# A change to a kernel

A Trainium2 kernel in raw Bass. Each change is traced through the code before it is run; then its result is given, and at the end why.

## The inputs

From the reference program:

~~~python
D_MODEL = 2048
BATCH = 1
SEQ = 256
DEPTH = 1
CHUNK = 64
N_MIXERS = 4
CONV_KERNEL = 31
LN_EPS = 1e-5
RWKV_HEAD_DIM = 64
RWKV_HEADS = D_MODEL // RWKV_HEAD_DIM
DECAY_LORA = 96
AAA_LORA = 96
GATE_LORA = 256
GN_EPS = 64e-5
SHORT_KERNEL = 3
FOX_HEAD_DIM = 128
FOX_HEADS = D_MODEL // FOX_HEAD_DIM
Q_BLOCK = 128
D_FF = 4 * D_MODEL
RMS_EPS = 1e-6
HEAD_DIM = 128
N_GDN_HEADS = 8
N_MOBA_HEADS = 8
GDN_WIDTH = N_GDN_HEADS * HEAD_DIM
MOBA_WIDTH = N_MOBA_HEADS * HEAD_DIM
MIX_WIDTH = GDN_WIDTH + MOBA_WIDTH
IN_PROJ_WIDTH = 4 * GDN_WIDTH + 2 * N_GDN_HEADS + 3 * MOBA_WIDTH
GDN_CONV = 4
GDN_CHUNK = 64
MOBA_BLOCK = 256
MOBA_TOPK = 3
MOBA_Q_CHUNK = 64
REL_BUCKETS = 32
REL_MAX_DIST = 128
MEM_LEN = 256
N_XATTN_HEADS = 4
XATTN_WIDTH = N_XATTN_HEADS * HEAD_DIM
D_FF_2 = 5632
FFN_CONV = 3
EPS = 1e-6
NEG = -1e30
_drawn_inputs = setup_inputs
def setup_inputs(seed=0):
    out = dict(first_inputs(seed))
    for name, value in second_inputs(seed + 1).items():
        if name != "x":
            out[name + "_2"] = value
    return out
def setup_inputs(seed=0):
    import zlib
    import numpy as np
    out = dict(_drawn_inputs(seed))
    spreads = {}
    factors = {'norm1_g': 3.925,
     'norm2_g': 2.963,
     'cc_b_in': 3.185,
     'cc_ln_g': 3.297,
     'cc_ln_b': 3.362,
     'mix_norm_g_2': 3.254,
     'gdn_norm_g_2': 8.0,
     'moba_norm_g_2': 4.376,
     'xattn_norm_g_2': 8.0,
     'mem_norm_g_2': 8.0,
     'ffn_norm_g_2': 12.363,
     'ffn_conv_b_2': 18.167,
     'final_norm_g_2': 7.895}
    for name, (base, spread) in spreads.items():
        noise = np.random.default_rng([zlib.crc32(name.encode()), seed]).standard_normal(out[name].shape)
        drawn = base * np.exp(spread * noise) if base else spread * noise
        out[name] = __import__('jax').numpy.asarray(drawn.astype(out[name].dtype))
    for name, factor in factors.items():
        out[name] = (out[name] * factor).astype(out[name].dtype)
    return out
~~~

## The kernel

This version passes the check below. Parts that the changes do not touch are left out, as marked.

~~~python
from contextlib import ExitStack
import numpy as np
import concourse.bass as bass
from concourse import mybir
F32 = mybir.dt.float32
F32R = mybir.dt.float32r
ALU = mybir.AluOpType
ACT = mybir.ActivationFunctionType
AX = mybir.AxisListType
P = 128
T = 256
TT = T // P
D = 2048
KT = D // P
COLS = 512
CT = COLS // P
PAIR = COLS // 2
PT = PAIR // P
# ... lines 19 to 27 left out
NM = 8
# ... lines 29 to 32 left out
NEG = -1e30
# ... lines 34 to 46 left out
BIAS_W = 384
# ... lines 48 to 64 left out
def bucket_rows():
    distance = 255 - np.arange(BIAS_W)
    hot = (rel_buckets(np.maximum(distance, 0))[None, :] == np.arange(BUCKETS)[:, None]).astype(np.float32)
    neg = np.where(distance >= 0, 0, NEG).astype(np.float32)
# ... lines 69 to 75 left out
    at, n = {}, 0
    for name, tiles in VECTORS:
        at[name] = n
        n += tiles
    for name, tiles, taps in FILTERS:
        at[name] = n
# ... lines 82 to 84 left out
class Signal:
    def __init__(self, handle, step=1):
        self.handle, self.step, self.count, self.values, self.rehearsing = handle, step, 0, {}, True
    def mark(self, *key):
        self.count += self.step
        if key:
            self.values[key] = self.count
        return self.handle, self.step
    def note(self, *key):
        self.values[key] = self.count
    def at(self, *key):
        if self.rehearsing:
            return self.handle, self.values.get(key, 1)
        return self.handle, self.values[key]
    def last(self):
        return self.handle, self.count
# ... lines 101 to 106 left out
        before = self.holder.get(i)
        self.holder[i], self.place[key] = key, i
        return self.buffers[i], self.given.get(before, [])
    def at(self, *key):
        return self.buffers[self.place.get(key, 0)]
    def give(self, key, *signals):
        self.given[key] = [s.last() for s in signals]
class Threads:
    def __init__(self):
        self.live = []
    def start(self, work):
        self.live.append(work)
# ... lines 119 to 122 left out
    def finish(self):
        while self.live:
            self.step()
def idle(n):
    for _ in range(n):
        yield
def after(n, work):
    yield from idle(n)
    yield from work
# ... lines 132 to 143 left out
    order = [("up", 0)]
# ... lines 145 to 147 left out
class Kernel:
    def __init__(self, nc, stack, dram):
        self.nc, self.stack, self.dram = nc, stack, dram
        self.signals = []
        self.pe_done, self.act_done, self.dve_done, self.pool_done = (
            self.new_signal(n) for n in ("pe_done", "act_done", "dve_done", "pool_done"))
# ... lines 154 to 158 left out
        self.bias_stored, self.x_stored = self.new_signal("bias_stored", 16), self.new_signal("x_stored", 16)
# ... lines 160 to 165 left out
    def new_signal(self, name, step=1):
# ... lines 167 to 174 left out
    def m(self, name):
        return self.mask[:, MASKS.index(name), :]
    def buffers(self):
# ... lines 178 to 193 left out
        self.row = {norm: rows[:, i % 2, :] for i, norm in enumerate(NORMS)}
# ... lines 195 to 197 left out
        self.eps = self.sbuf("epsilons", [P, 3])
# ... lines 199 to 208 left out
            self.mean, self.mem_col = sb("mean", [P, T]), sb("mem_column", [P, TT])
            self.conv_operand = Operand(self.mem.lo, sb("conv_lo", [P, KT, T], F32R))
        first, second = (b.rearrange("p k t -> p (k t)") for b in self.tmp_buf)
        self.hot, self.neg, self.rel = first[0:BUCKETS, 0:BIAS_W], second[0:NM, 0:BIAS_W], second[0:BUCKETS, COLS:COLS + NM]
# ... lines 213 to 260 left out
        self.pe_beside, self.act_beside, self.dve_beside, self.pool_beside = (Threads() for _ in range(4))
    def plan(self):
        d = self.dram
        self.parts, self.slots, self.on_pool = [], {}, []
        def product(key, name, col, pool, k0=0, n=D):
            first = len(self.parts)
# ... lines 267 to 270 left out
        for b in range(D // PAIR):
            first = len(self.parts)
# ... lines 273 to 309 left out
def spread_row(row, n):
    return row.unsqueeze(1).broadcast_to([P, n, T])
# ... lines 312 to 326 left out
    for n, part in enumerate(parts):
        sp.dma_start(k.w_raw[i % RAW][:, :, n * width:(n + 1) * width], part).then_inc(*k.w_landed[i % RAW].mark(i))
def act_hi(k, act, i):
    if i >= k.n_slots or i < k.n_plain:
        return
    act.wait_ge(*k.w_landed[i % RAW].at(i))
    if i >= k.n_plain + SPLIT:
        act.wait_ge(*k.pe_done.at("used", i - SPLIT))
    act.activation(k.w_hi[i % SPLIT], k.w_raw[i % RAW], ACT.Copy).then_inc(*k.act_done.mark("w_hi", i))
def dve_lo(k, dve, i):
    if i >= k.n_slots or i < k.n_plain or k.on_pool[i]:
        return
    dve.wait_ge(*k.act_done.at("w_hi", i))
    dve.tensor_tensor(k.w_lo[i % SPLIT], k.w_raw[i % RAW], k.w_hi[i % SPLIT].bitcast(F32), ALU.subtract).then_inc(
        *k.dve_done.mark("w_lo", i))
def pool_lo(k, pool, i):
# ... lines 343 to 345 left out
    pool.tensor_tensor(k.w_lo[i % SPLIT], k.w_raw[i % RAW], k.w_hi[i % SPLIT].bitcast(F32), ALU.subtract).then_inc(
        *k.pool_done.mark("w_lo", i))
def pe_product(k, pe, key, x, ready, tokens_out=False, k_tiles=range(KT), held=None, opening=True, closing=True,
# ... lines 349 to 355 left out
    for s, i in enumerate(k.slots[key]):
        hi, lo = k.w_hi[i % SPLIT], k.w_lo[i % SPLIT]
        pe.wait_ge(*k.lo_done(i))
        for part in range(TT if tokens_out else CT):
            for kk in range(SLOT_K):
# ... lines 361 to 373 left out
                for j, (stationary, moving) in enumerate(triples):
                    first = opening and n_k == 0 and j == 0
# ... lines 376 to 381 left out
def pe_plain_product(k, pe, key, x, ready, tokens_out=False):
# ... lines 383 to 385 left out
    for s, i in enumerate(k.slots[key]):
        w = k.w_raw[i % RAW]
        pe.wait_ge(*k.w_landed[i % RAW].at(i))
        for part in range(TT if tokens_out else CT):
            for kk in range(SLOT_K):
# ... lines 391 to 394 left out
                first, final = kt == 0, kt == KT - 1
# ... lines 396 to 405 left out
def act_product(k, act, key, evict=None):
    for i in k.slots[key]:
        if evict and i == k.slots[key][-1]:
            evict()
        act_hi(k, act, i + SPLIT)
        k.act_beside.step()
def dve_product(k, dve, key, evict=None):
    for i in k.slots[key]:
        if evict and i == k.slots[key][-1]:
            evict()
        dve_lo(k, dve, i + SPLIT)
        k.dve_beside.step()
# ... lines 418 to 421 left out
def act_part(k, act, x, g, n, src, made, name):
    act.wait_ge(*made)
    act.activation(x.hi[:, g * CT:g * CT + n, :], src, ACT.Copy).then_inc(*k.act_done.mark("hi", name, g))
def dve_part(k, dve, x, g, n, src, name):
    hi = x.hi[:, g * CT:g * CT + n, :]
    dve.wait_ge(*k.act_done.at("hi", name, g))
    dve.tensor_tensor(x.lo[:, g * CT:g * CT + n, :], src, hi.bitcast(F32), ALU.subtract).then_inc(
        *k.dve_done.mark("lo", name, g))
def act_squares(k, act, name, g, src, made, gain=None):
# ... lines 431 to 434 left out
    if gain is None:
        act.activation(sq, src, ACT.Square).then_inc(*k.act_done.mark("squares", name, g))
    else:
        for t in range(CT):
            done = act.activation(sq[:, t, :], src[:, t, :], ACT.Square, scale=k.col(gain, g * CT + t))
        done.then_inc(*k.act_done.mark("squares", name, g))
def dve_squares(k, dve, name, g, which=0, before=None):
    tiles = k.sq.at(name, g).rearrange("p k t -> p t k")
    out = k.sum_sq[:, which, :]
    dve.wait_ge(*k.act_done.at("squares", name, g))
    if g == 0:
        if before:
            dve.wait_ge(*k.pe_done.at("total", before))
        dve.tensor_reduce(out, tiles, AX.X, ALU.add).then_inc(*k.dve_done.mark("sums", name, g))
        k.sq.give((name, g), k.dve_done)
    else:
        dve.wait_ge(*k.dve_done.last())
        dve.tensor_reduce(k.partial, tiles, AX.X, ALU.add).then_inc(*k.dve_done.mark())
        k.sq.give((name, g), k.dve_done)
        dve.wait_ge(*k.dve_done.last())
        dve.tensor_tensor(out, out, k.partial, ALU.add).then_inc(*k.dve_done.mark("sums", name, g))
def pe_total(k, pe, norm, sums, n=1):
    bank, free = k.bank.take("total", norm)
# ... lines 458 to 460 left out
    pe.matmul(bank[:, 0:n * T], k.m("ones"), k.sum_sq[:, 0:n, :].rearrange("p n t -> p (n t)"), start=True, stop=True).then_inc(
        *k.pe_done.mark("total", norm))
def act_row(k, act, norm, row_free):
    act.wait_ge(*k.pe_done.at("total", norm))
    if row_free:
        act.wait_ge(*k.dve_done.at("applied", row_free))
    act.activation(k.row[norm], k.bank.at("total", norm)[:, 0:T], ACT.Sqrt, bias=k.eps[:, 0:1], scale=1.0 / D).then_inc(
        *k.act_done.mark("root", norm))
    k.bank.give(("total", norm), k.act_done)
def dve_row(k, dve, norm):
    dve.wait_ge(*k.act_done.at("root", norm))
    dve.reciprocal(k.row[norm], k.row[norm]).then_inc(*k.dve_done.mark("row", norm))
def dve_norm_group(k, dve, norm, src, gain, g, out):
    dve.wait_ge(*k.dve_done.at("row", norm))
    for t in range(CT):
        done = dve.scalar_tensor_tensor(out=out[:, t, :], in0=src[:, t, :], scalar=k.col(gain, g * CT + t), in1=k.row[norm],
                                        op0=ALU.mult, op1=ALU.mult)
    done.then_inc(*k.dve_done.mark("group", norm, g))
# ... lines 479 to 493 left out
def dve_times_row(k, dve, norm, out, psum, *key):
    dve.wait_ge(*k.dve_done.at("row", norm))
    dve.tensor_tensor(out, by_tile(psum), spread_row(k.row[norm], out.shape[1]), ALU.mult).then_inc(*k.dve_done.mark(*key))
    k.dve_done.note("applied", norm)
def dve_residual(k, dve, key, b, acc, before, bias=None):
# ... lines 499 to 504 left out
        done = dve.tensor_tensor(x, x, y, ALU.add)
# ... lines 506 to 509 left out
    done.then_inc(*k.dve_done.mark("added", *key))
    k.acc.give((acc,), k.dve_done)
def dve_prepare(k, dve, norm, b, gain, x, target_free):
# ... lines 513 to 515 left out
    dve.wait_ge(*k.dve_done.last())
    for t in range(CT):
        done = dve.tensor_scalar(tmp[:, t, :], k.x[:, b * CT + t, :], gain(b * CT + t), None, ALU.mult)
# ... lines 519 to 533 left out
def sp_conformer(k, sp):
# ... lines 535 to 546 left out
    for g in range(CT):
        sp_load(k, sp, RAW + g)
        tiles = slice(g * CT, (g + 1) * CT)
        sp.dma_start(k.mem_in[:, tiles, :], d["mem"][tiles].rearrange("k p t -> p k t")).then_inc(*k.mem_landed[g].mark(0))
def pool_conformer(k, pool):
    for i, v in enumerate([1e-6, 1e-5, 128e-6]):
        pool.memset(k.eps[:, i:i + 1], v).then_inc(*k.pool_done.mark("eps"))
    for buf in k.glu_buf:
        pool.memset(buf[:, :, 0:CONV_K - 1], 0.0).then_inc(*k.pool_done.mark("glu padded"))
def pe_sum_of_squares(k, pe, norm, n_before):
    yield from idle(n_before)
    bank, free = k.bank.take("total", norm)
# ... lines 559 to 576 stand in the diff
        pe.wait_ge(*k.dve_done.at("row", "mem_norm"))
        for t in range(TT):
            done = pe.transpose(bank[:, cut(t)], k.row["mem_norm"][:, cut(t)], k.m("identity"))
# ... lines 580 to 586 stand in the diff
        pe.wait_ge(*k.landed["more masks"].at(0))
        pe.wait_ge(*k.landed["one_hot"].at(0))
        pe.wait_ge(*k.landed["rel_bias"].at(0))
        pe.matmul(bank[0:NM, 0:BIAS_W], k.rel, k.hot, start=True, stop=True).then_inc(*k.pe_done.mark("bias rows"))
        yield
    def add_to_mean(b):
        bank = k.bank.at("mean")
        pe.wait_ge(*k.dve_done.at("u", b))
        for t in range(b * PT, (b + 1) * PT):
            done = pe.matmul(bank[:, 0:T], k.m("ones"), k.u[:, t, :], start=t == 0, stop=t == KT - 1)
        if b == D // PAIR - 1:
            done.then_inc(*k.pe_done.mark("mean"))
# ... lines 599 to 605 stand in the diff
        pe_plain_product(k, pe, ("cc_in", b), k.normed, lambda g: [k.dve_done.at("normed", g)])
        if b == 3:
            bank, free = k.bank.take("mean")
            for f in free:
                pe.wait_ge(*f)
        if b >= 3:
            add_to_mean(b - 3)
    def sums_of_layer_norm():
        for b in range(D // PAIR - 3, D // PAIR):
# ... lines 615 to 629 stand in the diff
    k.pe_beside.start(sums_of_layer_norm())
    pe_plain_product(k, pe, ("values",), k.mem_scaled, lambda g: [], tokens_out=True)
    k.pe_beside.finish()
    for b in range(CT):
        pe_product(k, pe, ("cc_out", b), k.conv_operand, operand_ready(k, "conv_out"), every=PT)
def act_conformer(k, act):
    d = k.dram
    act.dma_start(k.cols[:, 0:COL["cc_dw"]], d["feature_columns"][:, 0:COL["cc_dw"]]).then_inc(*k.landed["columns"].mark(0))
    act.dma_start(k.mask[:, 0:2], d["masks"][:, 0:2]).then_inc(*k.landed["masks"].mark(0))
    act.dma_start(k.cols[:, COL["cc_dw"]:], d["feature_columns"][:, COL["cc_dw"]:]).then_inc(*k.landed["filters"].mark(0))
    act.dma_start(k.hot, d["bucket_one_hot"]).then_inc(*k.landed["one_hot"].mark(0))
    act.dma_start(k.neg, d["bucket_neg"]).then_inc(*k.landed["bias_neg"].mark(0))
# ... lines 642 to 645 left out
    def scale(norm, gain, g, src, out, landed):
        act.wait_ge(*landed)
        for t in range(g * CT, (g + 1) * CT):
            done = act.activation(out[:, t, :], src[:, t, :], ACT.Copy, scale=k.col(gain, t))
        done.then_inc(*k.act_done.mark("scaled", norm, g))
    def square(norm, g, src):
        part = slice(g * CT, (g + 1) * CT)
        act.activation(k.squares[:, part, :], src[:, part, :], ACT.Square).then_inc(*k.act_done.mark("squares", norm, g))
    def root(norm):
        act.wait_ge(*k.pe_done.at("total", norm))
        act.activation(k.row[norm], k.bank.at("total", norm)[:, 0:T], ACT.Sqrt, bias=k.eps[:, 0:1], scale=1.0 / D).then_inc(
            *k.act_done.mark("root", norm))
        k.bank.give(("total", norm), k.act_done)
    for g in range(CT):
        scale("norm1", "norm1_g", g, k.x, k.normed, k.x_landed[g].at(0))
    for g in range(CT):
        square("norm1", g, k.x)
    act.wait_ge(*k.pool_done.at("eps"))
    root("norm1")
    for g in range(CT):
# ... lines 666 to 673 stand in the diff
        k.bank.give(("mem column",), k.act_done)
        yield
    def gates(b):
        g = k.gate.at(b)
        if b == 0:
            act.wait_ge(*k.dve_done.at("gate times row"))
        else:
            g, free = k.gate.take(b)
            for f in free:
                act.wait_ge(*f)
            act.wait_ge(*k.pe_done.at("cc_in", b))
        psum = k.acc.at(("cc_in", b))
        for t in range(PT):
            src = psum[:, t * T:(t + 1) * T] if b else g[:, t, :]
            done = act.activation(g[:, t, :], src, ACT.Sigmoid, bias=k.col("cc_b_in", KT + b * PT + t))
        done.then_inc(*k.act_done.mark("gate", b))
    for b in range(D // PAIR):
        act_product(k, act, ("cc_in", b), lambda: gates(b))
        if b == 0:
# ... lines 693 to 699 stand in the diff
        act.wait_ge(*k.act_done.at("mem column"))
        for t in range(TT):
# ... lines 702 to 727 stand in the diff
            done = act.activation(k.u[:, n, :], k.u[:, n, :], ACT.Silu, scale=k.col("cc_ln_g", n), bias=k.col("cc_ln_b", n))
# ... lines 729 to 734 stand in the diff
    if x is not None:
        act_prepare(k, act, norm, b, x, target_free)
    k.act_beside.start(after(1, act_squares_of_x(k, act, norm, b, k.dve_done.at("added", *key))))
def dve_conformer(k, dve):
# ... lines 739 to 744 stand in the diff
        hg = k.normed[:, g * CT:(g + 1) * CT, :]
        dve.wait_ge(*k.pe_done.at("used", 2 * g + 1))
        dve.tensor_tensor(hg, hg, spread_row(k.row["norm1"], CT), ALU.mult).then_inc(*k.dve_done.mark("normed", g))
    def bias_rows():
        dve.wait_ge(*k.pe_done.at("bias rows"))
# ... lines 750 to 755 stand in the diff
        dve.wait_ge(*k.dve_done.at("glu", b))
        for j in range(CONV_K):
            for t in range(PT):
                n = b * PT + t
                out, tap, w = k.u[:, n, :], src[:, t, j:j + T], k.col("cc_dw", n * CONV_K + j)
                if j == 0:
                    dve.tensor_scalar(out, tap, w, k.col("cc_dw_b", n), ALU.mult, ALU.add).then_inc(*k.dve_done.mark("tap", t, b, j))
                else:
                    dve.wait_ge(*k.dve_done.at("tap", t, b, j - 1))
                    dve.scalar_tensor_tensor(out=out, in0=tap, scalar=w, in1=out, op0=ALU.mult, op1=ALU.add).then_inc(
# ... lines 766 to 768 left out
        k.dve_done.note("u", b)
        k.glu.give((b,), k.dve_done)
    def first_block():
# ... lines 772 to 774 left out
        dve.tensor_tensor(g, by_tile(psum[:, 0:PAIR * PT]), spread_row(k.row["norm1"], PT), ALU.mult).then_inc(
# ... lines 776 to 779 left out
        dve.tensor_tensor(val, by_tile(psum[:, PAIR * PT:]), spread_row(k.row["norm1"], PT), ALU.mult).then_inc(
# ... lines 781 to 783 left out
        dve.wait_ge(*k.dve_done.last())
        dve.wait_ge(*k.act_done.at("gate", 0))
        for t in range(PT):
            done = dve.scalar_tensor_tensor(out=val[:, t, :], in0=val[:, t, :], scalar=k.col("cc_b_in", t), in1=g[:, t, :],
                                            op0=ALU.add, op1=ALU.mult)
# ... lines 789 to 792 left out
    def glu(b):
        if b == 0:
            first_block()
        else:
            psum = k.acc.at(("cc_in", b))
            out, free = k.glu.take(b)
            for f in free:
                dve.wait_ge(*f)
            dve.wait_ge(*k.act_done.at("gate", b))
            for t in range(PT):
                done = dve.scalar_tensor_tensor(
                    out=out[:, t, CONV_K - 1:], in0=psum[:, (PT + t) * T:(PT + t + 1) * T], scalar=k.col("cc_b_in", b * PT + t),
                    in1=k.gate.at(b)[:, t, :], op0=ALU.add, op1=ALU.mult)
            done.then_inc(*k.dve_done.mark("glu", b))
# ... lines 807 to 815 stand in the diff
        dve_times_row(k, dve, "mem_norm", k.mem_k, k.acc.at(("keys",)), "keys")
        k.acc.give((("keys",),), k.dve_done)
    for b in range(D // PAIR):
# ... lines 819 to 851 stand in the diff
        before = [k.act_done.at("squares", "norm1", b), k.x_landed[b].at(0)]
        dve_residual(k, dve, ("cc_out", b), b, ("cc_out", b), before, "cc_b_out")
        dve_prepare(k, dve, "norm2", b, lambda n: k.col("norm2_g", n), k.h, None)
        k.dve_beside.start(after(1, dve_squares_of_x(k, dve, "norm2", b, 0, "mem_norm")))
    for b in range(CT):
        dve_product(k, dve, ("cc_out", b), lambda: add(b))
def pe_mlp(k, pe):
    for kind, c in up_down(N_MLP):
        if kind == "up":
            for b in range(MLP_CHUNK // COLS):
                if c == 0 and b == 0:
                    k.pe_beside.start(after(3, pe_total_beside(k, pe, "norm2")))
# ... lines 864 to 877 left out
def act_mlp(k, act):
    def relu_squared(c, b):
        r = k.tmp.at("w1", c, b)
        for n, f in enumerate((ACT.Relu, ACT.Square)):
            act.wait_ge(*(k.act_done.last() if n else k.dve_done.at("scaled", "w1", c, b)))
            act.activation(r, r, f).then_inc(*k.act_done.mark())
        act.wait_ge(*(k.pe_done.at("w2", c - 2, CT - 1) if c >= 2 else k.pe_done.at("cc_out", CT - 1)))
# ... lines 885 to 900 left out
def dve_mlp(k, dve):
    def scale(c, b):
        r, free = k.tmp.take("w1", c, b)
        for f in free:
            dve.wait_ge(*f)
        dve.wait_ge(*k.pe_done.at("w1", c, b))
        dve_times_row(k, dve, "norm2", r, k.acc.at(("w1", c, b)), "scaled", "w1", c, b)
        k.acc.give((("w1", c, b),), k.dve_done)
        dve_part(k, dve, k.mlp_mid[c % 2], b, CT, r, ("hidden", c))
        k.tmp.give(("w1", c, b), k.dve_done)
    def add(c, b):
        before = [k.dve_done.at("added", "w2", c - 1, b)] if c else [k.act_done.at("squares", "norm2", b)]
# ... lines 913 to 931 left out
def pe_two_norms(k, pe):
    bank, free = k.bank.take("total", "mix_norm")
# ... lines 934 to 937 left out
    pe.matmul(bank, k.m("ones"), k.sum_sq.rearrange("p n t -> p (n t)"), start=True, stop=True).then_inc(
        *k.pe_done.mark("total", "mix_norm"))
    yield
def act_two_norms(k, act):
    r1, r2 = k.row["final1"], k.row["mix_norm"]
    act.wait_ge(*k.pe_done.at("total", "mix_norm"))
    act.wait_ge(*k.dve_done.at("applied", "layer_norm"))
    act.activation(r1, k.bank.at("total", "mix_norm")[:, 0:T], ACT.Sqrt, bias=k.eps[:, 0:1], scale=1.0 / D).then_inc(
        *k.act_done.mark("root", "final1"))
    act.wait_ge(*k.dve_done.at("mean of scaled squares"))
    act.activation(r2, r2, ACT.Sqrt, bias=k.eps[:, 0:1], scale=1.0 / D).then_inc(*k.act_done.mark("root", "mix_norm"))
    yield
def dve_two_norms(k, dve):
    r1, r2 = k.row["final1"], k.row["mix_norm"]
    dve_row(k, dve, "final1")
    dve.wait_ge(*k.dve_done.last())
    dve.tensor_tensor(r2, k.bank.at("total", "mix_norm")[:, T:2 * T], r1, ALU.mult).then_inc(*k.dve_done.mark())
    k.bank.give(("total", "mix_norm"), k.dve_done)
    dve.wait_ge(*k.dve_done.last())
    dve.tensor_tensor(r2, r2, r1, ALU.mult).then_inc(*k.dve_done.mark("mean of scaled squares"))
    dve.wait_ge(*k.act_done.at("root", "mix_norm"))
    dve.reciprocal(r2, r2).then_inc(*k.dve_done.mark())
    dve.wait_ge(*k.dve_done.last())
    dve.tensor_tensor(r2, r2, r1, ALU.mult).then_inc(*k.dve_done.mark("row", "mix_norm"))
    yield
    for g in range(CT):
        xg = k.x[:, g * CT:(g + 1) * CT, :]
        dve.wait_ge(*k.act_done.at("squares", "mix_norm", g))
        dve.wait_ge(*k.act_done.at("squares", "final1", g))
        dve_norm_group(k, dve, "final1", xg, "final_g", g, xg)
        yield
def pe_gates(k, pe):
    yield from idle(3)
    bank, free = k.bank.take("token column")
    for f in free:
        pe.wait_ge(*f)
    pe.wait_ge(*k.dve_done.at("row", "mix_norm"))
    for t in range(TT):
        done = pe.transpose(bank[:, cut(t)], k.row["mix_norm"][:, cut(t)], k.m("identity"))
# ... lines 977 to 979 left out
    bank, free = k.bank.take("b and a")
# ... lines 981 to 994 left out
    bank, free = k.bank.take("sums of g")
# ... lines 996 to 1000 left out
        done = pe.matmul(bank[:, (TT + t) * NG:(TT + t + 1) * NG], k.m("same_chunk"), k.g[:, t, :], start=True, stop=True)
    done.then_inc(*k.pe_done.mark("sums of g"))
    yield
def act_gates(k, act):
    yield from idle(2)
    act.wait_ge(*k.landed["w_ba"].at(0))
    act.activation(k.w_ba_hi, k.w_ba, ACT.Copy).then_inc(*k.act_done.mark("w_ba_hi"))
# ... lines 1008 to 1010 left out
    act.activation(k.token_col, columns, ACT.Copy).then_inc(*k.act_done.mark("token column"))
# ... lines 1012 to 1017 left out
    for t in range(TT):
        act.activation(k.ba[:, t, :], k.bank.at("b and a")[:, t * n:(t + 1) * n], ACT.Copy, scale=k.token_col[:, t:t + 1]).then_inc(
            *k.act_done.mark("b and a"))
    k.bank.give(("b and a",), k.act_done)
    act.wait_ge(*k.act_done.last())
    act.activation(k.beta, k.ba[:, :, 0:NG], ACT.Exp, scale=-1.0).then_inc(*k.act_done.mark("beta exp"))
    ab = k.small[:, 1]
    act.wait_ge(*k.dve_done.at("a plus bias"))
    act.activation(ab, k.small[:, 0], ACT.Abs).then_inc(*k.act_done.mark())
    act.wait_ge(*k.act_done.last())
    act.activation(ab, ab, ACT.Exp, scale=-1.0).then_inc(*k.act_done.mark())
    act.wait_ge(*k.act_done.last())
    act.activation(ab, ab, ACT.Ln, bias=k.m("ones")[:, 0:1]).then_inc(*k.act_done.mark("softplus log"))
# ... lines 1031 to 1038 left out
def dve_gates(k, dve):
    yield from idle(2)
    dve.wait_ge(*k.act_done.at("w_ba_hi"))
    dve.tensor_tensor(k.w_ba_lo, k.w_ba, k.w_ba_hi.bitcast(F32), ALU.subtract).then_inc(*k.dve_done.mark("w_ba_lo"))
# ... lines 1043 to 1049 left out
    dve.tensor_tensor(e, k.ba[:, :, NG:2 * NG], wide(k.dt_bias), ALU.add).then_inc(*k.dve_done.mark("a plus bias"))
    dve.wait_ge(*k.act_done.at("beta exp"))
    dve.tensor_scalar(k.beta, k.beta, 1.0, None, ALU.add).then_inc(*k.dve_done.mark())
    dve.wait_ge(*k.dve_done.last())
    dve.reciprocal(k.beta, k.beta).then_inc(*k.dve_done.mark("beta"))
    dve.wait_ge(*k.act_done.at("softplus log"))
    dve.scalar_tensor_tensor(out=sp, in0=e, scalar=0.0, in1=ab, op0=ALU.max, op1=ALU.add).then_inc(*k.dve_done.mark())
    dve.wait_ge(*k.act_done.at("a"))
    dve.wait_ge(*k.dve_done.last())
    dve.scalar_tensor_tensor(out=k.g, in0=sp, scalar=-1.0, in1=wide(k.a_log), op0=ALU.mult, op1=ALU.mult).then_inc(
# ... lines 1060 to 1062 left out
    bank = k.bank.at("sums of g")
# ... lines 1064 to 1067 left out
    dve.wait_ge(*k.dve_done.last())
    dve.tensor_tensor(k.k_decay, whole, k.cum, ALU.subtract).then_inc(*k.dve_done.mark("k_decay log"))
    k.bank.give(("sums of g",), k.dve_done)
    dve.wait_ge(*k.act_done.at("cum exp"))
    dve.tensor_tensor(k.beta_decay, k.beta_decay, k.beta, ALU.mult).then_inc(*k.dve_done.mark("gates"))
    yield
def pe_column_sums(k, pe, name, g, n_before, n_after):
    flat = k.sq.at(name, g).rearrange("p k t -> p (k t)")
    yield from idle(n_before)
    for half in range(2):
        bank, free = k.bank.take(name, g, half)
        for f in free:
            pe.wait_ge(*f)
        pe.wait_ge(*k.act_done.at("squares", name, g))
        pe.matmul(bank, k.m("ones"), flat[:, half * 512:(half + 1) * 512], start=True, stop=True).then_inc(
# ... lines 1083 to 1085 left out
def act_column_roots(k, act, name, g, src, made, n_before, n_after, scale, eps):
# ... lines 1087 to 1089 left out
    for half in range(2):
        act.wait_ge(*k.pe_done.at(name, g, half))
        act.activation(flat[:, half * 512:(half + 1) * 512], k.bank.at(name, g, half), ACT.Sqrt, bias=k.eps[:, eps:eps + 1],
                       scale=scale).then_inc(*k.act_done.mark("root", name, g, half))
# ... lines 1094 to 1100 left out
        part = slice(half * 512, (half + 1) * 512)
# ... lines 1102 to 1121 left out
        bank, free = k.bank.take(*key)
# ... lines 1123 to 1127 left out
        bank = open_bank("rows", g, t)
# ... lines 1129 to 1135 left out
        bank = open_bank("kk", g, t)
# ... lines 1137 to 1140 left out
        bank = open_bank("qk", g, t)
# ... lines 1142 to 1147 left out
        bank = open_bank("a turned", g, t)
# ... lines 1149 to 1152 left out
        bank = open_bank("qk turned", g, t)
# ... lines 1154 to 1185 left out
        bank = open_bank("k turned", g, t)
# ... lines 1187 to 1191 left out
        bank = open_bank("v", g, t)
# ... lines 1193 to 1197 left out
        bank = open_bank("w", g, t)
# ... lines 1199 to 1225 left out
        bank = open_bank("o", g, c)
# ... lines 1227 to 1241 left out
        bank, d = k.bank.at("rows", g, t), k.decay[t]
# ... lines 1243 to 1275 left out
        bank = k.bank.at("k turned", g, t)
# ... lines 1277 to 1309 left out
        done = dve.tensor_copy(k.spread[:, :, cut(t)], k.g[:, t, hs].unsqueeze(2).broadcast_to([P, CT, P]))
# ... lines 1311 to 1320 left out
        bank = k.bank.at("kk", g, t)
# ... lines 1322 to 1339 left out
        a, at, u = k.a[t], k.a_t[t], k.u_t[t]
# ... lines 1341 to 1344 left out
            dve.scalar_tensor_tensor(out=out, in0=out, scalar=-1.0, in1=four(k.m("identity")), op0=ALU.mult, op1=ALU.add).then_inc(
                *k.dve_done.mark(name, g, 1, t))
# ... lines 1347 to 1363 left out
        bank = k.bank.at("k turned", g, t)
# ... lines 1365 to 1411 left out
    at = [0, width[0]]
    def open_bank(*key):
        bank, free = k.bank.take(*key)
# ... lines 1415 to 1417 left out
    bank = open_bank(name, "scores", h)
# ... lines 1419 to 1421 left out
        done = pe.matmul(bank[:, at[t]:at[t] + width[t]], q_t[:, cut(t)], k_t[:, 0:width[t]], start=True, stop=True)
# ... lines 1423 to 1427 left out
    bank = open_bank(name, "turned", h)
    pe.wait_ge(*k.dve_done.at(name, "shares", h))
    for i, (t, n) in enumerate(blocks):
        done = pe.transpose(bank[:, cut(i)], e[:, at[t] + n * P:at[t] + (n + 1) * P], k.m("identity"))
    done.then_inc(*k.pe_done.mark(name, "turned", h))
    yield
    bank = open_bank(name, "out", h)
# ... lines 1435 to 1438 left out
        done = pe.matmul(bank[:, first_t * P:T], v[n], p_t[:, mine[0] * P:(mine[-1] + 1) * P], start=n == 0,
                         stop=n == max(tiles) - 1, skip_group_check=True)
    done.then_inc(*k.pe_done.mark(name, "out", h))
    yield
def act_head(k, act, name, h, e, p_t, small, out, tiles, scale, biased, e_free):
    width = [n * P for n in tiles]
    at, total = [0, width[0]], sum(width)
# ... lines 1446 to 1466 left out
def dve_head(k, dve, name, h, e, small, tiles, scale, bias, e_free):
    width = [n * P for n in tiles]
    at = [0, width[0]]
# ... lines 1470 to 1473 left out
    if bias is not None:
# ... lines 1475 to 1479 left out
        dve.scalar_tensor_tensor(out=e[:, P:P + T], in0=src[:, P:P + T], scalar=scale, in1=bias, op0=ALU.mult, op1=ALU.add).then_inc(
# ... lines 1481 to 1483 left out
        dve.wait_ge(*k.dve_done.last())
    for t in range(TT):
        dve.tensor_reduce(neg_max[:, t:t + 1], src[:, at[t]:at[t] + width[t]], AX.X, ALU.max).then_inc(*k.dve_done.mark())
    dve.wait_ge(*k.dve_done.last())
    dve.tensor_scalar(neg_max, neg_max, -scale_in, None, ALU.mult).then_inc(*k.dve_done.mark(name, "maxima", h))
# ... lines 1489 to 1491 left out
    dve.wait_ge(*k.dve_done.last())
    for t in range(TT):
        seg = slice(at[t], at[t] + width[t])
        dve.tensor_scalar(e[:, seg], e[:, seg], inv[:, t:t + 1], None, ALU.mult).then_inc(*k.dve_done.mark(name, "shares", h))
# ... lines 1496 to 1509 left out
def pe_mixer(k, pe):
# ... lines 1511 to 1521 left out
        yield from in_turn([moba_head(h) for h in range(NM)], 3)
        for g in range(2):
            yield from pe_column_sums(k, pe, "moba norm", g, 1, 1)
    def turn_v(g):
        yield from idle(TURN_AFTER - 1)
        for t in range(TT):
# ... lines 1528 to 1530 left out
            pe.wait_ge(*k.act_done.at("silu", g, 2))
# ... lines 1532 to 1535 left out
    side = sides()
# ... lines 1537 to 1540 left out
        for part in range(4):
# ... lines 1542 to 1554 left out
def act_mixer(k, act):
    d = k.dram
    def start():
        act.wait_ge(*k.pe_done.at("w2", N_MLP - 1, CT - 1))
        act.wait_ge(*k.dve_done.at("mlp over"))
        act.dma_start(k.w_ba, d["w_in_2"][:, 4 * GW:4 * GW + 2 * NG].rearrange("(k p) n -> p k n", p=P)).then_inc(
            *k.landed["w_ba"].mark(0))
        act.dma_start(k.dt_bias, d["dt_bias"].partition_broadcast(P)).then_inc(*k.landed["heads"].mark(0))
        act.dma_start(k.a_log, d["a_log"].partition_broadcast(P)).then_inc(*k.landed["heads"].mark(0))
        yield from act_two_norms(k, act)
# ... lines 1565 to 1578 left out
        yield from in_turn([moba_head(h) for h in range(NM)], 3)
        for g in range(2):
            yield from moba_norm(g)
    def silu(g, part, out):
        act.wait_ge(*k.dve_done.at("taps", g, part))
        act.activation(out, out, ACT.Silu).then_inc(*k.act_done.mark("silu", g, part))
        yield
    def turn_v(g):
        for t in range(TT):
            act.wait_ge(*k.pe_done.at("v turned", g, t))
            act.wait_ge(*k.dve_done.at("gates"))
            for h in range(CT):
                c = g * CT + h
                act.activation(k.v_beta[g][:, t, h, :], k.bank.at("v turned", g, t)[:, cut(h)], ACT.Copy,
                               scale=k.beta[:, t, c:c + 1]).then_inc(*k.act_done.mark("v turned", g))
# ... lines 1594 to 1598 left out
    def copy_tokens(b):
# ... lines 1600 to 1603 left out
        for t in range(TT):
            act.activation(half[:, t, :], psum[:, t * COLS:(t + 1) * COLS], ACT.Copy, scale=k.token_col[:, t:t + 1]).then_inc(
# ... lines 1606 to 1610 left out
        for part in range(4):
# ... lines 1612 to 1629 left out
def dve_mixer(k, dve):
    def start():
        dve.wait_ge(*k.pe_done.at("w2", N_MLP - 1, CT - 1))
        dve.wait_ge(*k.act_done.at("hi", "mix_norm", CT - 1))
        yield from dve_two_norms(k, dve)
# ... lines 1635 to 1647 left out
        yield from in_turn([moba_head(h) for h in range(NM)], 3)
        for g in range(2):
            yield from moba_norm(g)
    def taps(g, part, out):
        for j in range(GDN_K):
            for t in range(CT):
                w = k.col("gdn_conv_w_2", (part * NG + g * CT + t) * GDN_K + j)
                tap = k.pad[:, t, j:j + T]
                if j == 0:
# ... lines 1657 to 1659 left out
                    dve.tensor_scalar(out[:, t, :], tap, w, None, ALU.mult).then_inc(*k.dve_done.mark("tap", g, part, t, j))
                else:
                    dve.wait_ge(*k.dve_done.at("tap", g, part, t, j - 1))
                    dve.scalar_tensor_tensor(out=out[:, t, :], in0=tap, scalar=w, in1=out[:, t, :], op0=ALU.mult,
                                             op1=ALU.add).then_inc(*k.dve_done.mark("tap", g, part, t, j))
# ... lines 1665 to 1667 left out
    def padded(g, part):
        key = ("w_in", part, g)
        dve.wait_ge(*k.pe_done.at(*key))
        if g or part:
            dve.wait_ge(*k.dve_done.last())
# ... lines 1673 to 1689 left out
    def add(b):
# ... lines 1691 to 1696 left out
        for part in range(4):
# ... lines 1698 to 1704 left out
    for n, (half, b) in enumerate(W_OUT_ORDER):
        if n == 2:
            k.dve_beside.finish()
        dve_product(k, dve, ("w_out", half, b), (lambda: add(b)) if half else None)
def pool_mixer(k, pool):
# ... lines 1710 to 1712 left out
    pool.memset(k.pad[:, :, 0:GDN_K - 1], 0.0).then_inc(*k.pool_done.mark("pad zeros"))
    def sides():
        yield from idle(DELTA_0)
        yield from pool_delta(k, pool, 0)
        yield from pool_delta(k, pool, 1)
    k.pool_beside.start(sides())
    for key in k.slots:
        if key[0] in ("w_in", "moba", "w_out"):
            pool_product(k, pool, key)
# ... lines 1722 to 1728 stand in the diff
    pe_product(k, pe, ("xq",), k.mid, operand_ready(k, "xattn_norm"))
    k.pe_beside.finish()
    def head(h):
        own = slice(h * HD, (h + 1) * HD)
        e = k.cross_e[h % 3]
        return pe_head(k, pe, "cross", h, k.cross_q[:, h, :], k.mem_k[:, h, :], [k.mem_v[:, 0, own], k.mem_v[:, 1, own]],
                       e[:, 0:512], e[:, 512:1024], [k.dve_done.at("cross q"), k.act_done.at("values")], [2, 2])
    for _ in in_turn([head(h) for h in range(NX)], 3):
# ... lines 1737 to 1739 left out
def act_cross(k, act):
    k.act_beside.start(after(3, act_row_beside(k, act, "xattn_norm", "final1")))
    act_product(k, act, ("xq",))
    k.act_beside.finish()
# ... lines 1744 to 1754 left out
def dve_cross(k, dve):
# ... lines 1756 to 1768 left out
    def add(b):
        before = [k.act_done.at("squares", "xattn_norm", b)]
# ... lines 1771 to 1787 left out
def act_ffn(k, act):
    def silu(c):
        g = k.ffn_gate.at(c)
        act.wait_ge(*k.dve_done.at("ffn taps", c))
        act.activation(g, g, ACT.Silu).then_inc(*k.act_done.mark("ffn silu", c))
        yield
# ... lines 1794 to 1810 left out
def dve_ffn(k, dve):
    def taps(c):
# ... lines 1813 to 1816 left out
        for j in range(FFN_K):
            for t in range(CT):
                w, tap = k.col("ffn_conv_w_2", (c * CT + t) * FFN_K + j), pad[:, t, j:j + T]
                if j == 0:
                    dve.wait_ge(*k.dve_done.at("ffn padded", c))
                    dve.tensor_scalar(g[:, t, :], tap, w, k.col("ffn_conv_b_2", c * CT + t), ALU.mult, ALU.add).then_inc(
                        *k.dve_done.mark("ffn tap", c, t, j))
                else:
                    dve.wait_ge(*k.dve_done.at("ffn tap", c, t, j - 1))
                    dve.scalar_tensor_tensor(out=g[:, t, :], in0=tap, scalar=w, in1=g[:, t, :], op0=ALU.mult,
                                             op1=ALU.add).then_inc(*k.dve_done.mark("ffn tap", c, t, j))
# ... lines 1828 to 1841 left out
    def hidden(c):
# ... lines 1843 to 1845 left out
        dve.tensor_tensor(g, g, by_tile(k.acc.at(("up", c))), ALU.mult).then_inc(*k.dve_done.mark("ffn hidden", c))
# ... lines 1847 to 1849 left out
    def add(c, b):
        before = [k.dve_done.at("added", "ffn_down", c - 1, b)] if c else [k.act_done.at("squares", "ffn_norm", b)]
# ... lines 1852 to 1865 left out
    for g in range(CT):
        xg = k.x[:, g * CT:(g + 1) * CT, :]
        dve.wait_ge(*k.act_done.at("squares", "final2", g))
        dve_norm_group(k, dve, "final2", xg, "final_norm_g_2", g, xg)
def pool_ffn(k, pool):
# ... lines 1871 to 1874 left out
    for c in range(N_FFN):
        g = k.ffn_gate.at(c)
        pool.wait_ge(*k.act_done.at("ffn silu", c))
        if c == 0:
            pool.wait_ge(*k.dve_done.at("row", "ffn_norm"))
        pool.tensor_tensor(g, g, spread_row(k.row["ffn_norm"], CT), ALU.mult).then_inc(*k.pool_done.mark("ffn scaled", c))
def sp_store(k, sp):
    for g in range(CT):
        tiles = slice(g * CT, (g + 1) * CT)
        sp.wait_ge(*k.dve_done.at("group", "final2", g))
        sp.dma_start(k.dram["out"][tiles].rearrange("k p t -> p k t"), k.x[:, tiles, :]).then_inc(*k.x_stored.mark(g))
    sp.wait_ge(*k.x_stored.at(CT - 1))
    sp.wait_ge(*k.bias_stored.at(0))
# ... lines 1888 to 1934 left out
def layout(inputs):
# ... lines 1936 to 1948 left out
    hot, neg = bucket_rows()
# ... lines 1950 to 1954 left out
def kernel(**inputs):
# ... lines 1956 to 1958 left out
    arrays, dram = {}, {}
    for name, a in layout(inputs).items():
        arrays[f"in_{name}"] = a
        dram[name] = nc.dram_tensor(f"in_{name}", a.shape, mybir.dt.from_np(a.dtype), kind="ExternalInput").ap()
    dram["out"] = nc.dram_tensor("out_features", [KT, P, T], F32, kind="ExternalOutput").ap()
    dram["bias_rows"] = nc.dram_tensor("bias_rows", [NM, P, BIAS_W], F32, kind="Internal").ap()
# ... lines 1965 to 1967 left out
~~~

## The check

Each version is built for the chip and then run in the instruction-level simulator with its race detector on. The run must end, and the outputs must be finite and agree with the reference within bounds. A version can fail by a data race, a semaphore race, a deadlock, NaN or inf, wrong values, a read of memory that it has not written, or a refusal by the build. The simulator fills memory that was never written with NaN and refuses most reads of bytes that still belong to an earlier tile.

## Change 1, to the kernel above

~~~diff
--- before.py
+++ after.py
@@ -559,18 +559,23 @@
     for f in free:
         pe.wait_ge(*f)
     pe.wait_ge(*k.landed["masks"].at(0))
-    for g in range(CT):
-        pe.wait_ge(*k.act_done.at("squares", norm, g))
-        for t in range(g * CT, (g + 1) * CT):
-            done = pe.matmul(bank[:, 0:T], k.m("ones"), k.squares[:, t, :], start=t == 0, stop=t == KT - 1)
-        if g % 2 == 0:
-            yield
-    done.then_inc(*k.pe_done.mark("total", norm))
-    yield
+    pe.wait_ge(*k.dve_done.at("squares added", norm))
+    pe.matmul(bank[:, 0:T], k.m("ones"), k.squares[:, 0, :], start=True, stop=True).then_inc(*k.pe_done.mark("total", norm))
+    yield
+def dve_sum_of_squares(k, dve, norm):
+    group = [k.squares[:, g * CT:(g + 1) * CT, :].rearrange("p k t -> p (k t)") for g in range(CT)]
+    dve.wait_ge(*k.act_done.at("squares", norm, 1))
+    dve.tensor_tensor(group[0], group[0], group[1], ALU.add).then_inc(*k.dve_done.mark())
+    dve.wait_ge(*k.act_done.at("squares", norm, 3))
+    dve.tensor_tensor(group[2], group[2], group[3], ALU.add).then_inc(*k.dve_done.mark())
+    for other, n in ((group[2], 4 * T), (group[0][:, 2 * T:4 * T], 2 * T), (group[0][:, T:2 * T], T)):
+        dve.wait_ge(*k.dve_done.last())
+        dve.tensor_tensor(group[0][:, 0:n], group[0][:, 0:n], other, ALU.add).then_inc(*k.dve_done.mark())
+    k.dve_done.note("squares added", norm)
 def pe_conformer(k, pe):
     k.pe_beside.start(pe_sum_of_squares(k, pe, "norm1", 4))
     def mem_column():
-        yield from idle(16)
+        yield from idle(26)
         bank, free = k.bank.take("mem column")
         for f in free:
             pe.wait_ge(*f)
@@ -580,7 +585,7 @@
         done.then_inc(*k.pe_done.mark("mem column"))
         yield
     def bias_rows():
-        yield from idle(20)
+        yield from idle(30)
         bank, free = k.bank.take("bias rows")
         for f in free:
             pe.wait_ge(*f)
@@ -599,7 +604,7 @@
     for b in range(D // PAIR):
         if b == 0:
             pe_plain_product(k, pe, ("cc_in", b), k.normed, lambda g: [k.act_done.at("scaled", "norm1", g)])
-            k.pe_beside.start(pe_sum_of_squares(k, pe, "mem_norm", 1))
+            k.pe_beside.start(pe_sum_of_squares(k, pe, "mem_norm", 10))
             k.pe_beside.start(mem_column())
             k.pe_beside.start(bias_rows())
             continue
@@ -615,15 +620,13 @@
             add_to_mean(b)
         yield
         yield
+        yield
         bank, free = k.bank.take("variance")
         for f in free:
             pe.wait_ge(*f)
-        for b in range(D // PAIR):
-            pe.wait_ge(*k.act_done.at("squares", "layer_norm", b))
-            for t in range(b * PT, (b + 1) * PT):
-                done = pe.matmul(bank[:, 0:T], k.m("ones"), k.squares[:, t, :], start=t == 0, stop=t == KT - 1)
-            if b % 4 == 3 and b != D // PAIR - 1:
-                yield
+        pe.wait_ge(*k.dve_done.at("squares added", "layer_norm"))
+        for t in range(PT):
+            done = pe.matmul(bank[:, 0:T], k.m("ones"), k.squares[:, t, :], start=t == 0, stop=t == PT - 1)
         done.then_inc(*k.pe_done.mark("variance"))
         yield
     pe_plain_product(k, pe, ("keys",), k.mem_scaled, lambda g: [k.act_done.at("scaled", "mem_norm", g)])
@@ -666,8 +669,9 @@
         scale("mem_norm", "mem_norm_g_2", g, k.mem_in, k.mem_scaled, k.mem_landed[g].at(0))
         square("mem_norm", g, k.mem_in)
     def mem_norm():
+        yield from idle(12)
         root("mem_norm")
-        yield from idle(12)
+        yield from idle(16)
         act.wait_ge(*k.pe_done.at("mem column"))
         columns = k.bank.at("mem column")[:, 0:T].rearrange("p (t n) -> p t n", t=TT)[:, :, 0]
         act.activation(k.mem_col, columns, ACT.Copy).then_inc(*k.act_done.mark("mem column"))
@@ -693,7 +697,7 @@
             k.act_beside.start(mem_norm())
         if b == 5:
             act.wait_ge(*k.dve_done.at("bias rows"))
-            act.dma_start(d["bias_rows"], k.neg.unsqueeze(1).broadcast_to([NM, P, BIAS_W])).then_inc(*k.bias_stored.mark(0))
+            act.dma_start(d["bias_rows"][:, 0, :], k.neg).then_inc(*k.bias_stored.mark(0))
     act_product(k, act, ("keys",))
     def values():
         act.wait_ge(*k.pe_done.at("values"))
@@ -702,26 +706,19 @@
             act.activation(k.mem_v[:, t, :], k.acc.at(("values",))[:, t * COLS:(t + 1) * COLS], ACT.Copy,
                            scale=k.mem_col[:, t:t + 1]).then_inc(*k.act_done.mark("values"))
         k.acc.give((("values",),), k.act_done)
-    def layer_norm():
-        act.wait_ge(*k.pe_done.at("mean"))
-        act.activation(k.mean, k.bank.at("mean")[:, 0:T], ACT.Copy, scale=1.0 / D).then_inc(*k.act_done.mark("mean"))
-        k.bank.give(("mean",), k.act_done)
-        yield
-        for b in range(D // PAIR):
-            part = slice(b * PT, (b + 1) * PT)
-            act.wait_ge(*k.dve_done.at("centred", b))
-            act.activation(k.squares[:, part, :], k.u[:, part, :], ACT.Square).then_inc(*k.act_done.mark("squares", "layer_norm", b))
-        yield
-        yield
-        act.wait_ge(*k.pe_done.at("variance"))
-        act.activation(k.row["layer_norm"], k.bank.at("variance")[:, 0:T], ACT.Sqrt, bias=k.eps[:, 1:2], scale=1.0 / D).then_inc(
-            *k.act_done.mark("root", "layer_norm"))
-        k.bank.give(("variance",), k.act_done)
-        yield
-    k.act_beside.start(layer_norm())
-    act_product(k, act, ("values",), values)
     k.act_beside.finish()
+    act.wait_ge(*k.pe_done.at("mean"))
+    act.activation(k.mean, k.bank.at("mean")[:, 0:T], ACT.Copy, scale=1.0 / D).then_inc(*k.act_done.mark("mean"))
+    k.bank.give(("mean",), k.act_done)
     for b in range(D // PAIR):
+        part = slice(b * PT, (b + 1) * PT)
+        act.wait_ge(*k.dve_done.at("centred", b))
+        act.activation(k.squares[:, part, :], k.u[:, part, :], ACT.Square).then_inc(*k.act_done.mark("squares", "layer_norm", b))
+    act.wait_ge(*k.pe_done.at("variance"))
+    act.activation(k.row["layer_norm"], k.bank.at("variance")[:, 0:T], ACT.Sqrt, bias=k.eps[:, 1:2], scale=1.0 / D).then_inc(
+        *k.act_done.mark("root", "layer_norm"))
+    k.bank.give(("variance",), k.act_done)
+    def silu(b):
         part = slice(b * PT, (b + 1) * PT)
         act.wait_ge(*k.dve_done.at("row applied", b))
         for n in range(b * PT, (b + 1) * PT):
@@ -729,6 +726,19 @@
         done.then_inc(*k.act_done.mark("silu", b))
         act.wait_ge(*k.act_done.last())
         act.activation(k.conv_operand.hi[:, part, :], k.u[:, part, :], ACT.Copy).then_inc(*k.act_done.mark("hi", "conv_out", b))
+    first = k.slots["cc_out", 0][0]
+    silu(0)
+    act_hi(k, act, first)
+    silu(1)
+    silu(2)
+    act_hi(k, act, first + 1)
+    silu(3)
+    act_hi(k, act, first + 2)
+    values()
+    silu(4)
+    act_hi(k, act, first + 3)
+    for b in range(5, D // PAIR):
+        silu(b)
     for b in range(CT):
         act_product(k, act, ("cc_out", b), lambda: act_next(k, act, "norm2", b, k.h, ("cc_in", D // PAIR - 1), ("cc_out", b)))
 def act_next(k, act, norm, b, x, target_free, key):
@@ -739,6 +749,7 @@
     dve.wait_ge(*k.landed["columns"].at(0))
     dve.tensor_tensor(k.double_gain, k.col("final_g", 0, KT), k.col("mix_norm_g_2", 0, KT), ALU.mult).then_inc(
         *k.dve_done.mark("double gain"))
+    dve_sum_of_squares(k, dve, "norm1")
     dve_row(k, dve, "norm1")
     dve.wait_ge(*k.dve_done.at("row", "norm1"))
     for g in range(CT):
@@ -750,6 +761,9 @@
         dve.wait_ge(*k.landed["bias_neg"].at(0))
         dve.tensor_tensor(k.neg, k.neg, k.bank.at("bias rows")[0:NM, 0:BIAS_W], ALU.add).then_inc(*k.dve_done.mark("bias rows"))
         k.bank.give(("bias rows",), k.dve_done)
+        yield
+    def mem_squares():
+        dve_sum_of_squares(k, dve, "mem_norm")
         yield
     def convolve(b):
         src = k.glu.at(b)
@@ -807,9 +821,11 @@
             k.gate.give((b,), k.dve_done)
             k.acc.give((("cc_in", b),), k.dve_done)
         k.dve_beside.start(convolve(b))
-        if b == 1:
+        if b == 0:
+            k.dve_beside.start(after(3, mem_squares()))
+        if b == 2:
             k.dve_beside.start(after(2, dve_row_beside(k, dve, "mem_norm")))
-        if b == 3:
+        if b == 4:
             k.dve_beside.start(after(2, bias_rows()))
     def keys():
         dve.wait_ge(*k.pe_done.at("keys"))
@@ -819,33 +835,49 @@
         dve_product(k, dve, ("cc_in", b), lambda: glu(b))
     dve_product(k, dve, ("keys",), keys)
     k.dve_beside.finish()
-    def layer_norm():
-        for b in range(D // PAIR):
-            ub = k.u[:, b * PT:(b + 1) * PT, :]
-            dve.wait_ge(*k.act_done.at("mean"))
-            dve.tensor_tensor(ub, ub, spread_row(k.mean, PT), ALU.subtract).then_inc(*k.dve_done.mark("centred", b))
-        yield from idle(3)
-        dve_row(k, dve, "layer_norm")
-        yield
-    k.dve_beside.start(layer_norm())
-    dve_product(k, dve, ("values",))
-    k.dve_beside.finish()
-    row = k.row["layer_norm"]
+    def add_squares(b):
+        out, part = k.squares[:, 0:PT, :], k.squares[:, b * PT:(b + 1) * PT, :]
+        dve.wait_ge(*k.act_done.at("squares", "layer_norm", b))
+        if b > 1:
+            dve.wait_ge(*k.dve_done.at("square added", b - 1))
+        dve.tensor_tensor(out, out, part, ALU.add).then_inc(*k.dve_done.mark("square added", b))
+    for b in range(D // PAIR):
+        ub = k.u[:, b * PT:(b + 1) * PT, :]
+        dve.wait_ge(*k.act_done.at("mean"))
+        dve.tensor_tensor(ub, ub, spread_row(k.mean, PT), ALU.subtract).then_inc(*k.dve_done.mark("centred", b))
+        if b >= 2:
+            add_squares(b - 1)
+    add_squares(D // PAIR - 1)
+    k.dve_done.note("squares added", "layer_norm")
+    dve_row(k, dve, "layer_norm")
+    def scale(b):
+        ub = k.u[:, b * PT:(b + 1) * PT, :]
+        dve.wait_ge(*k.dve_done.at("row", "layer_norm"))
+        dve.tensor_tensor(ub, ub, spread_row(k.row["layer_norm"], PT), ALU.mult).then_inc(*k.dve_done.mark("row applied", b))
     def low(b):
         part = slice(b * PT, (b + 1) * PT)
         dve.wait_ge(*k.act_done.at("hi", "conv_out", b))
         hi = k.conv_operand.hi[:, part, :].bitcast(F32)
         dve.tensor_tensor(k.conv_operand.lo[:, part, :], k.u[:, part, :], hi, ALU.subtract).then_inc(
             *k.dve_done.mark("lo", "conv_out", b))
-    for b in range(D // PAIR):
-        ub = k.u[:, b * PT:(b + 1) * PT, :]
-        dve.wait_ge(*k.dve_done.at("row", "layer_norm"))
-        dve.wait_ge(*k.act_done.at("squares", "layer_norm", b))
-        dve.tensor_tensor(ub, ub, spread_row(row, PT), ALU.mult).then_inc(*k.dve_done.mark("row applied", b))
-        if b >= 2:
-            low(b - 2)
-    low(D // PAIR - 2)
-    low(D // PAIR - 1)
+    first = k.slots["cc_out", 0][0]
+    for b in range(4):
+        scale(b)
+    low(0)
+    dve_lo(k, dve, first)
+    low(1)
+    scale(4)
+    low(2)
+    dve_lo(k, dve, first + 1)
+    scale(5)
+    low(3)
+    dve_lo(k, dve, first + 2)
+    scale(6)
+    scale(7)
+    low(4)
+    dve_lo(k, dve, first + 3)
+    for b in range(5, D // PAIR):
+        low(b)
     k.dve_done.note("applied", "layer_norm")
     dve.wait_ge(*k.bias_stored.at(0))
     def add(b):
@@ -1722,7 +1754,7 @@
 def sp_bias(k, sp):
     sp.wait_ge(*k.pe_done.at("o", 1, NCH - 1))
     sp.wait_ge(*k.bias_stored.at(0))
-    skew = bass.AP(k.dram["bias_rows"].tensor, P - 1, [[BIAS_W - 1, P], [P * BIAS_W, NM], [1, T]])
+    skew = bass.AP(k.dram["bias_rows"].tensor, P - 1, [[-1, P], [P * BIAS_W, NM], [1, T]])
     sp.dma_start(k.bias_sb, skew).then_inc(*k.landed["bias"].mark(0))
 def pe_cross(k, pe):
     k.pe_beside.start(after(3, pe_total_beside(k, pe, "xattn_norm")))
~~~

### Trace

1. Hunks in order.
 - `pe_sum_of_squares`: 16 matmuls become one on `k.squares[:, 0, :]`, waiting on "squares added". New `dve_sum_of_squares` folds `k.squares` in place.
 - Idle counts: `mem_column` 16 to 26, PE `bias_rows` 20 to 30, mem_norm total 1 to 10.
 - Variance: matmuls on two tiles, after one more yield.
 - ACT `mem_norm`: idle 12, root, idle 16.
 - The `bias_rows` store shrinks to one row per head; the `sp_bias` skew step goes from `BIAS_W-1` to -1.
 - ACT layer norm leaves the `values` product; `silu`, `act_hi` and `values()` are ordered by hand.
 - DVE: norm1 and mem_norm folds; row and bias threads start one block later; layer norm, `scale`, `low` and `dve_lo` are ordered by hand.

2. The fold. `group[g]` is 4 tiles, 1024 columns.
 - `group[0] += group[1]` waits on "squares" 1, an ACT count that also covers group 0.
 - `group[2] += group[3]` waits on "squares" 3.
 - Each loop trip begins with `dve.wait_ge(*k.dve_done.last())`, so the same-engine read-after-write that the Trainium skill's VectorE page warns about has its semaphore. Widths are 1024, 512, 256, ending in tile 0.
 - The sum covers 16 tiles, each once. The note is set after the last mark, and PE waits on it. Slices in and out are disjoint or identical. The values match.

3. Does ACT overwrite `k.squares` for mem_norm while DVE or PE still use norm1's? `root("norm1")` waits `pe_done.at("total", "norm1")`, that matmul waits on the fold, and the mem_norm squares follow on ACT. For layer_norm squares, `root("mem_norm")` stands earlier on ACT and waits on that total; `k.act_beside.finish()` guarantees it was issued. Closed by the total wait in `root`.

4. Startup cycle? DVE's norm1 fold needs only ACT squares, which need `x_landed`. PE's total comes at its fifth step, then ACT's root, then `dve_row`. Between the norm1 squares and root, ACT waits only on "eps". The mem_norm squares need `mem_landed`, behind `sp_load(RAW + g)`, which lean on block 0's PE products alone. No cycle.

5. Side-thread timing. `pe_done.at("used", 2 * g + 1)` gives two feature tiles per slot and eight slots per block, so ACT and DVE take eight steps a block. PE's stepping line is left out; eight per block is assumed, in line with the old counts.
 - DVE `mem_squares`: `after(3)` from block 0's last slot runs at block 1 slot 2, needing only ACT's prologue.
 - PE mem_norm total: step 11, block 2 slot 2.
 - ACT root: step 13, block 2 slot 4.
 - DVE row: started in `glu(2)`, runs at block 3 slot 1.
 - PE mem column: step 27, block 4 slot 2. ACT waits for it at step 29, block 4 slot 4.
 - PE bias rows: step 31, block 4 slot 6. DVE adds at block 5 slot 1, ACT stores after block 5.
 
 Every wait looks at an event earlier in the pipeline. ACT held at block 4 has already issued `gates(3)`, so PE and DVE can reach block 4.

6. Bank order changes: "mean" is taken after block 3, now before "mem column" and "bias rows". With four banks: norm1 0, mem_norm 1, mean 2, mem column 3, bias rows 0, variance 1. With three: mean 2, mem column 0, bias rows 1, variance 2, after ACT gave mean back. Only a two-bank rotation would hit the open mean. The pool size is left out; no printed line shows that conflict.

7. The bias store. Old element (p, h, t) was 127 + 383p + 49152h + t, that is row p, column 127 - p + t. New: 127 - p + 49152h + t, row 0, same column. The column range is 0 to 382, below 384. Exactly the bytes stored by `d["bias_rows"][:, 0, :]` are read, after `bias_stored.at(0)`; both sides of the store are [8, 384]. A negative step on a DRAM source is not discussed by the Trainium skill; the innermost run remains contiguous. Values and bounds agree.

8. Layer-norm squares. PE's first side step in `values` adds blocks 5 to 7 and marks "mean". ACT then copies the mean, and DVE centres 0, 1, 2, and calls `add_squares(1)`, which waits on "squares" 1 (covering 0). ACT has had "centred" 0 and 1, so it proceeds. Trip 7 centres block 7 and adds 6; then `add_squares(7)`. From b = 2 each waits on "square added" b-1. Two tiles hold the sums, and PE sums both with `start=t == 0, stop=t == PT - 1`. PE waits mid-`values` while ACT and DVE need nothing later from PE. Closed.

9. `scale(b)` no longer waits on "squares" b before overwriting `u`. DVE already waited for squares 7 in `add_squares(7)`, and "row" lies after ACT's root. The row count also covers DVE's own centring. No race.

10. Hand order at the end. ACT: silu 0, hi first, silu 1, silu 2, hi first+1, silu 3, hi first+2, values, silu 4, hi first+3, silu 5 to 7. DVE: scale 0-3, low 0, lo first, low 1, scale 4, low 2, lo first+1, scale 5, low 3, lo first+2, scale 6, 7, low 4, lo first+3, low 5-7. `silu(4)` needs scale 4, issued before low 2; silu 5-7 need scales issued before low 4. Each `dve_lo` comes after its `act_hi` can run. `values()` needs PE to finish `values`, which no longer depends on ACT after the variance. Weight landings need PE releases from `values` slots only. The four hand-called slots replace the removed product's `i + SPLIT` calls if SPLIT is 4; that constant is left out.

11. `silu(0)` now writes `k.conv_operand.hi`, which is `self.mem.lo`, before `act.wait_ge(*k.pe_done.at("values"))`. Does PE still read those bytes as `k.mem_scaled`? The line binding `mem_scaled` is left out. If it were `mem.lo`, `values` slots after the variance would race with this write where the two touch the same tiles. A separate "conv_lo" was allocated instead of `mem.hi`, which fits `mem.hi` holding the live scaled memory and `mem.lo` something dead by then. This is not proved, and no printed line shows an overlap.

12. `root("layer_norm")` writes a row shared by parity with an earlier norm; variance lies behind all of norm1's readers. The `tmp_buf` reuse keeps `dve.wait_ge(*k.bias_stored.at(0))`. Both hold.

13. Weighing: no printed line yields a fault. The riskiest new access is the early `conv_operand.hi` write of step 11, whose closing binding is unseen; next come the bank count and the negative step. For the rewritten sums, the wait on "squares added" closes the access. The forecast is a pass.

Verdict before the run: it passes the check (chance of passing: 77 in 100).

### Result

The version was refused by the build.

~~~text
ValueError: I-28573: neuron-cc cannot compile the DMA traced at kernel.py:1758. Its source access pattern on bias_rows is [[-1, 128], [49152, 8], [1, 256]] ([step, count] in elements, after Bass reshaped it to match the other side), starting at element 127. Dim 0 has a step of -1, and only a later dim may step backwards through DRAM. Issue one DMA for each step of dim 0, or copy in forward order and reorder afterwards (a matmul with a flipped identity reverses the partitions of finite values).
  line 1998, in kernel: r = run_bass_kernel_spmd(nc, [arrays], core_ids=[0])
~~~

## Trying a fix

Step 7 recounted the new skew correctly as 127 - p + 49152h + t and left its negative step open; that is the fault. The message's [[-1, 128], [49152, 8], [1, 256]] from element 127 is this source, and dim 0 may not step backwards. One DMA per partition keeps the one-row store.

~~~diff
--- before.py
+++ after.py
@@ -1755,6 +1755,7 @@
     sp.wait_ge(*k.pe_done.at("o", 1, NCH - 1))
     sp.wait_ge(*k.bias_stored.at(0))
-    skew = bass.AP(k.dram["bias_rows"].tensor, P - 1, [[-1, P], [P * BIAS_W, NM], [1, T]])
-    sp.dma_start(k.bias_sb, skew).then_inc(*k.landed["bias"].mark(0))
+    for p in range(P):
+        skew = bass.AP(k.dram["bias_rows"].tensor, P - 1 - p, [[P * BIAS_W, 1], [P * BIAS_W, NM], [1, T]])
+        sp.dma_start(k.bias_sb[p:p + 1], skew).then_inc(*k.landed["bias"].mark(0))
 def pe_cross(k, pe):
     k.pe_beside.start(after(3, pe_total_beside(k, pe, "xattn_norm")))
~~~

Each DMA starts at element 127 - p and has no backward step, so the refusal goes and the same bytes arrive. Its destination is one partition, disjoint from the others. The last mark of key 0 asks for all 128 completions, 2048 in all, so readers wait for every partition. New risks are that count, the partition slice of an unseen tensor, and a hidden fault elsewhere, chiefly the early write of step 11. A pass is still likelier. Chance of passing: 77 in 100.

The patched version passed the check.

The run confirms that 128 forward loads of one partition each build, agree with the reference and raise no race; the version was not run on a chip. The patch cures the fault for the check and keeps the one-row store. It gives up the single load: `sp_bias` now issues 128 DMAs on one semaphore. The total of 2048 takes a step of 16 for `k.landed["bias"]`; the line that defines it is left out. That step 11's early write and the hand orders are safe is shown only by this run as a whole.

## Why change 1 failed

The rule is the message's own: only a later dim may step backwards through DRAM. It concerns the sign of the outermost step, so addresses in bounds do not satisfy it. Before the change the store wrote P copies of each head's row, and the load moved one row down and one column back per partition, a forward step of `BIAS_W - 1` = 383. Storing a single row removed the rows that made this step forward.

On a chip. The build refuses this version, so no program exists and nothing reaches a chip.

The trace in hindsight. Step 7 reached the deciding line and went wrong there. It showed that the new addresses name the stored bytes, then wrote "the innermost run remains contiguous. Values and bounds agree." Correct addresses were taken for a legal operand, and a contiguous last dimension says nothing about dim 0.

The printed code showed what to question: in a hand-built `bass.AP`, `[BIAS_W - 1, P]` had become `[-1, P]`, the one place in the diff where such a pattern gained a new kind of step, on a DMA that the build must compile. Step 13 listed it third among the risks, below two concerns about lines that are left out. Its sentence "no printed line yields a fault" is false, because the printed `skew` line is the one that brings the refusal.

The address arithmetic of step 7 stands, and the patched version relies on it: each of its loads starts at element 127 - p. Its "Exactly the bytes stored" is slightly too strong: the store writes columns 0 to 383 of each row and the load reads 0 to 382, so every byte read is stored but column 383 is not read.

To carry over. When a change to a hand-built DMA access pattern turns a step negative, check which dimension carries it as well as which bytes it names: this build refuses a backward step through DRAM in dim 0.
